# Order of the projection pairs in the second sequence half of a fused RG-LRU, differential-attention and memory-attention layer

A Trainium2 kernel in Tile, reviewed for correctness before it was run.

## The reference

~~~python
import math
import jax, jax.numpy as jnp
from jax import lax
import numpy as np
D_MODEL = 1024
BATCH = 1
SEQ = 2048
DEPTH = 1
N_MEM = 256
RMS_EPS = 1e-6
RG_HEADS = 8
RG_HEAD_DIM = 64
RG_W = RG_HEADS * RG_HEAD_DIM
CONV_WIDTH = 4
LRU_C = 8.0
DA_HEADS = 4
DA_HEAD_DIM = 64
DA_V_DIM = 2 * DA_HEAD_DIM
DA_W = DA_HEADS * DA_V_DIM
LAYER_INDEX = 1
LAMBDA_INIT = 0.8 - 0.6 * math.exp(-0.3 * (LAYER_INDEX - 1))
Q_BLOCK = 128
XA_HEADS = 4
XA_HEAD_DIM = 128
XA_W = XA_HEADS * XA_HEAD_DIM
D_MIX = RG_W + DA_W + XA_W
IN_SPLITS = [RG_W, RG_W,
             DA_HEADS * 2 * DA_HEAD_DIM, DA_HEADS * 2 * DA_HEAD_DIM,
             DA_W, DA_W,
             XA_W, XA_W]
D_IN = sum(IN_SPLITS)
kernel_name = "hymba_style_rglru_diffattn_memxattn_layer"
def rms_norm(x, g, eps=RMS_EPS):
    xf = x.astype(jnp.float32)
    y = xf * lax.rsqrt(jnp.mean(xf * xf, axis=-1, keepdims=True) + eps)
    return (y * g.astype(jnp.float32)).astype(x.dtype)
def causal_depthwise_conv(x, w, b):
    s = x.shape[1]
    xp = jnp.pad(x, ((0, 0), (CONV_WIDTH - 1, 0), (0, 0)))
    y = b
    for k in range(CONV_WIDTH):
        y = y + w[k] * xp[:, k:k + s]
    return y
def rg_lru(xc, w_rg_a, b_rg_a, w_rg_x, b_rg_x, lru_lambda):
    b_, s, _ = xc.shape
    xh = xc.reshape(b_, s, RG_HEADS, RG_HEAD_DIM)
    r = jax.nn.sigmoid(jnp.einsum('bshi,hij->bshj', xh, w_rg_a)
                       + b_rg_a.reshape(RG_HEADS, RG_HEAD_DIM))
    i = jax.nn.sigmoid(jnp.einsum('bshi,hij->bshj', xh, w_rg_x)
                       + b_rg_x.reshape(RG_HEADS, RG_HEAD_DIM))
    r = r.reshape(b_, s, RG_W).astype(jnp.float32)
    i = i.reshape(b_, s, RG_W).astype(jnp.float32)
    log_a = -LRU_C * r * jax.nn.softplus(-lru_lambda.astype(jnp.float32))
    a = jnp.exp(log_a)
    mult = jnp.sqrt(jnp.maximum(1.0 - jnp.exp(2.0 * log_a), 0.0))
    u = mult * (i * xc.astype(jnp.float32))
    def combine(c1, c2):
        a1, b1 = c1
        a2, b2 = c2
        return a1 * a2, a2 * b1 + b2
    _, h = lax.associative_scan(combine, (a, u), axis=1)
    return h.astype(xc.dtype)
def diff_attention(q, k, v, lam):
    s = q.shape[1]
    scale = DA_HEAD_DIM ** -0.5
    q1, q2 = q[..., 0, :], q[..., 1, :]
    k1, k2 = k[..., 0, :], k[..., 1, :]
    outs = []
    for blk in range(s // Q_BLOCK):
        q0, kend = blk * Q_BLOCK, (blk + 1) * Q_BLOCK
        mask = (q0 + jnp.arange(Q_BLOCK))[:, None] >= jnp.arange(kend)[None, :]
        s1 = jnp.einsum('bqhd,bkhd->bhqk', q1[:, q0:kend], k1[:, :kend]).astype(jnp.float32) * scale
        s2 = jnp.einsum('bqhd,bkhd->bhqk', q2[:, q0:kend], k2[:, :kend]).astype(jnp.float32) * scale
        p1 = jax.nn.softmax(jnp.where(mask, s1, -jnp.inf), axis=-1)
        p2 = jax.nn.softmax(jnp.where(mask, s2, -jnp.inf), axis=-1)
        p = (p1 - lam * p2).astype(v.dtype)
        outs.append(jnp.einsum('bhqk,bkhe->bqhe', p, v[:, :kend]))
    return jnp.concatenate(outs, axis=1)
def mem_cross_attention(q, km, vm):
    sc = jnp.einsum('bshd,bmhd->bhsm', q, km).astype(jnp.float32) * (XA_HEAD_DIM ** -0.5)
    p = jax.nn.softmax(sc, axis=-1).astype(vm.dtype)
    return jnp.einsum('bhsm,bmhd->bshd', p, vm)
def setup_inputs(seed: int = 0) -> dict:
    key = jax.random.key(seed)
    ks = jax.random.split(key, 24)
    f32 = jnp.float32
    nrm = lambda k, shp, sc: jax.random.normal(k, shp, f32) * sc
    a0 = jax.random.uniform(ks[10], (RG_W,), f32, 0.9, 0.999)
    base = a0 ** (1.0 / LRU_C)
    lru_lambda = jnp.log(base / (1.0 - base))
    return {
        "x": nrm(ks[0], (BATCH, SEQ, D_MODEL), 1.0),
        "mem": nrm(ks[1], (BATCH, N_MEM, D_MODEL), 1.0),
        "g_pre": 1.0 + nrm(ks[2], (D_MODEL,), 0.02),
        "g_mem": 1.0 + nrm(ks[3], (D_MODEL,), 0.02),
        "w_in": nrm(ks[4], (D_MODEL, D_IN), D_MODEL ** -0.5),
        "w_mem_kv": nrm(ks[5], (D_MODEL, 2 * XA_W), D_MODEL ** -0.5),
        "conv_w": nrm(ks[6], (CONV_WIDTH, RG_W), CONV_WIDTH ** -0.5),
        "conv_b": nrm(ks[7], (RG_W,), 0.01),
        "w_rg_a": nrm(ks[8], (RG_HEADS, RG_HEAD_DIM, RG_HEAD_DIM), RG_HEAD_DIM ** -0.5),
        "b_rg_a": nrm(ks[9], (RG_W,), 0.01),
        "w_rg_x": nrm(ks[11], (RG_HEADS, RG_HEAD_DIM, RG_HEAD_DIM), RG_HEAD_DIM ** -0.5),
        "b_rg_x": nrm(ks[12], (RG_W,), 0.01),
        "lru_lambda": lru_lambda,
        "lambda_q1": nrm(ks[13], (DA_HEAD_DIM,), 0.1),
        "lambda_k1": nrm(ks[14], (DA_HEAD_DIM,), 0.1),
        "lambda_q2": nrm(ks[15], (DA_HEAD_DIM,), 0.1),
        "lambda_k2": nrm(ks[16], (DA_HEAD_DIM,), 0.1),
        "g_subln": 1.0 + nrm(ks[17], (DA_V_DIM,), 0.02),
        "w_out": nrm(ks[18], (D_MIX, D_MODEL), D_MIX ** -0.5),
        "g_post": 1.0 + nrm(ks[19], (D_MODEL,), 0.02),
    }
def reference(x, mem, g_pre, g_mem, w_in, w_mem_kv, conv_w, conv_b, w_rg_a, b_rg_a,
              w_rg_x, b_rg_x, lru_lambda, lambda_q1, lambda_k1, lambda_q2, lambda_k2,
              g_subln, w_out, g_post):
    b_, s, _ = x.shape
    memn = rms_norm(mem, g_mem)
    km, vm = jnp.split(memn @ w_mem_kv, 2, axis=-1)
    km = km.reshape(b_, N_MEM, XA_HEADS, XA_HEAD_DIM)
    vm = vm.reshape(b_, N_MEM, XA_HEADS, XA_HEAD_DIM)
    lam = (jnp.exp(jnp.sum(lambda_q1.astype(jnp.float32) * lambda_k1.astype(jnp.float32)))
           - jnp.exp(jnp.sum(lambda_q2.astype(jnp.float32) * lambda_k2.astype(jnp.float32)))
           + LAMBDA_INIT)
    for _ in range(DEPTH):
        hn = rms_norm(x, g_pre)
        proj = hn @ w_in
        cuts = np.cumsum(IN_SPLITS)[:-1].tolist()
        rg_x, rg_g, da_q, da_k, da_v, da_g, xa_q, xa_g = jnp.split(proj, cuts, axis=-1)
        xc = causal_depthwise_conv(rg_x, conv_w, conv_b)
        y_rg = rg_lru(xc, w_rg_a, b_rg_a, w_rg_x, b_rg_x, lru_lambda) * jax.nn.silu(rg_g)
        q = da_q.reshape(b_, s, DA_HEADS, 2, DA_HEAD_DIM)
        k = da_k.reshape(b_, s, DA_HEADS, 2, DA_HEAD_DIM)
        v = da_v.reshape(b_, s, DA_HEADS, DA_V_DIM)
        o = diff_attention(q, k, v, lam)
        o = rms_norm(o, g_subln) * (1.0 - LAMBDA_INIT)
        y_da = o.reshape(b_, s, DA_W) * jax.nn.silu(da_g)
        oc = mem_cross_attention(xa_q.reshape(b_, s, XA_HEADS, XA_HEAD_DIM), km, vm)
        y_xa = oc.reshape(b_, s, XA_W) * jax.nn.silu(xa_g)
        y = jnp.concatenate([y_rg, y_da, y_xa], axis=-1) @ w_out
        x = x + rms_norm(y, g_post)
    return x
_first_inputs = setup_inputs
def setup_inputs(seed=0):
    import zlib
    import numpy as np
    out = dict(_first_inputs(seed))
    spreads = {}
    factors = {}
    for name, (base, spread) in spreads.items():
        noise = np.random.default_rng([zlib.crc32(name.encode()), seed]).standard_normal(out[name].shape)
        drawn = base * np.exp(spread * noise) if base else spread * noise
        out[name] = __import__('jax').numpy.asarray(drawn.astype(out[name].dtype))
    for name, factor in factors.items():
        out[name] = (out[name] * factor).astype(out[name].dtype)
    return out
_narrow_inputs = setup_inputs
def setup_inputs(seed=0):
    out = dict(_narrow_inputs(seed))
    wider = {'g_mem': 12.0,
     'b_rg_a': 12.0,
     'b_rg_x': 12.0,
     'lambda_k1': 3.19,
     'g_subln': 6.05,
     'g_post': 4.51}
    for name, times in wider.items():
        mean = out[name].mean()
        out[name] = (mean + times * (out[name] - mean)).astype(out[name].dtype)
    return out
_drawn_inputs = setup_inputs
def setup_inputs(seed=0):
    import zlib
    import numpy as np
    out = dict(_drawn_inputs(seed))
    spreads = {}
    factors = {'b_rg_a': 4.003, 'b_rg_x': 3.154, 'lambda_k2': 2.775}
    for name, (base, spread) in spreads.items():
        noise = np.random.default_rng([zlib.crc32(name.encode()), seed]).standard_normal(out[name].shape)
        drawn = base * np.exp(spread * noise) if base else spread * noise
        out[name] = __import__('jax').numpy.asarray(drawn.astype(out[name].dtype))
    for name, factor in factors.items():
        out[name] = (out[name] * factor).astype(out[name].dtype)
    return out
~~~

## The kernel before

This version deadlocked:

~~~text
DeadlockException: Deadlock detected!
Tile kv_12401 (needed by I-12402, InstDMACopy from kernel.py::512) is waiting for a slot of tag 'big' of pool 'big' (bufs=6); all of that tag's slots are held by kv_10469, kv_10899, wout_11586, wout_11587, wout_11832, wout_11833.
Tile xapt_12026 (needed by I-12027, InstTensorCopy from kernel.py::434) is waiting for a slot of tag 'f4' of pool 'p4' (bufs=7); all of that tag's slots are held by km_11484, wo_11866, wo_11870, xap_11918, yg_11827, yg_11858, yg_12001.
Tile yraw_12433 (needed by I-12434, InstDMACopy from kernel.py::765) is waiting for a slot of tag 'raw' of pool 'praw' (bufs=3); all of that tag's slots are held by yraw_12096, yraw_12177, yraw_12410.
If the tiles on a line above must be live at the same time, raise bufs= for their tag or give some of them another tag.
  line 884, in kernel: with _tile.TileContext(nc) as tc:
~~~

~~~python
import math
from contextlib import ExitStack
import concourse.bass as bass
import concourse.tile as tile
from concourse import mybir
from concourse._compat import with_exitstack
from concourse.masks import make_identity
F32 = mybir.dt.float32
F32R = mybir.dt.float32r
AF = mybir.ActivationFunctionType
ALU = mybir.AluOpType
AX = mybir.AxisListType
D = 1024
SEQ = 2048
KB = D // 128
CH = 512
NCH = SEQ // CH
NT = SEQ // 128
NMEM = 256
EPS = 1e-6
LAMBDA_INIT = 0.8 - 0.6 * math.exp(-0.3 * 0.0)
XA_SCALE = 128.0 ** -0.5
DA_SCALE = 0.125
NEG = -1e30
PACE = ((3.08, 5.93, 2.17), (2.8, 6.45, 2.2), (2.22, 8.21, 2.08))
S_GAP, SS_WAIT = 1.2, 6.25
XT_GAP, X1W = 1, 3.17
SQ0, SQ1, SQ_GAP = 0.1, 1.12, 1.39
RGW, XAW, XAT = 5.0, 1.77, 6.23
PRIO, PRS, PRX, PRN, PRM, PRR = 1000, 500, 500, 60, 261, -200
N_E = 12
PAIRS = (
    [("qk", h, (8 + h, 12 + h)) for h in (0, 1)]
    + [("v", 0, (16, 17)), ("g", 0, (20, 21))]
    + [("qk", h, (8 + h, 12 + h)) for h in (2, 3)]
    + [("v", 1, (18, 19)), ("g", 1, (22, 23))]
    + [("xa", h, (28 + h, 24 + h)) for h in range(4)]
    + [("rg", b, (b, 4 + b)) for b in range(4)]
)
ORDER_A = (0, 2, 3, 12, 1, 8, 4, 6, 13, 7, 9, 14, 10, 15, 11, 5)
ORDER_B = (0, 2, 12, 3, 8, 1, 13, 9, 4, 6, 14, 7, 10, 5, 15, 11)
MEM_PAIRS = [(0, 1), (2, 3), (4, 5), (6, 7)]
V_GPRE, V_GMEM, V_CW = 0, 8, 16
V_CB, V_BA, V_BX, V_LRU, V_SUB, V_N = 16, 20, 24, 28, 32, 49
@with_exitstack
def hybrid_layer(
    ctx: ExitStack,
    tc: tile.TileContext,
    x: bass.AP,
    mem: bass.AP,
    w_in: bass.AP,
    w_mem: bass.AP,
    w_out: bass.AP,
    w_rg: bass.AP,
    vecs: bass.AP,
    lams: bass.AP,
    g_post: bass.AP,
    out: bass.AP,
):
    nc = tc.nc
    PS = bass.MemoryType.PSUM
    const = ctx.enter_context(tc.tile_pool(name="const", bufs=1))
    tiny = ctx.enter_context(tc.tile_pool(name="tiny", bufs=3))
    big = ctx.enter_context(tc.tile_pool(name="big", bufs=6))
    pe = ctx.enter_context(tc.tile_pool(name="pe", bufs=N_E))
    pw = ctx.enter_context(tc.tile_pool(name="pw", bufs=6))
    p4 = ctx.enter_context(tc.tile_pool(name="p4", bufs=7))
    praw = ctx.enter_context(tc.tile_pool(name="praw", bufs=3))
    pt_p = ctx.enter_context(tc.tile_pool(name="pt", bufs=2))
    p2 = ctx.enter_context(tc.tile_pool(name="p2", bufs=9))
    psM = ctx.enter_context(tc.tile_pool(name="psM", bufs=2, space=PS))
    psS = ctx.enter_context(tc.tile_pool(name="psS", bufs=3, space=PS))
    psO = ctx.enter_context(tc.tile_pool(name="psO", bufs=1, space=PS))
    psT = ctx.enter_context(tc.tile_pool(name="psT", bufs=2, space=PS))
    dr = ctx.enter_context(tc.tile_pool(name="dr", bufs=1, space=bass.MemoryType.DRAM))
    def f4(name, shape=(128, 1024), dt=F32, pool=p4):
        return pool.tile(list(shape), dt, tag="f4", name=name)
    def f2(name, shape=(128, 516), dt=F32, pool=p2):
        return pool.tile(list(shape), dt, tag="f2", name=name)
    def bigt(name, shape, dt=F32R):
        return big.tile(list(shape), dt, tag="big", name=name)
    def ps_m(name, shape=(128, 512)):
        return psM.tile(list(shape), F32, tag="M", name=name)
    def ps_s(name, shape=(128, 512)):
        return psS.tile(list(shape), F32, tag="S", name=name)
    def ps_o(name, shape=(128, 512)):
        return psO.tile(list(shape), F32, tag="O", name=name)
    def ps_t(name, shape=(128, 512)):
        return psT.tile(list(shape), F32, tag="T", name=name)
    def asf(ap):
        return ap.bitcast(F32)
    QD = [[dr.tile([2, 3, 64, CH], F32, name=f"QD{h}{c}") for c in range(NCH)] for h in range(4)]
    KD = [[dr.tile([2, 2, 64, CH], F32, name=f"KD{h}{c}") for c in range(NCH)] for h in range(4)]
    VD = [[dr.tile([128, 2, 4, 128], F32, name=f"VD{h}{c}") for c in range(NCH)] for h in range(4)]
    GD = [[dr.tile([128, CH], F32, name=f"GD{h}{c}") for c in range(NCH)] for h in range(4)]
    KMD = dr.tile([4, 128, 4, 256], F32, name="KMD")
    RGD = dr.tile([4, 128, 2, 256], F32, name="RGD")
    YD = [[dr.tile([4, 128, 4, 128], F32, name=f"YD{g}{c}") for c in range(NCH)] for g in range(3)]
    ident = const.tile([128, 128], F32, name="ident")
    ones_r = const.tile([128, 128], F32R, name="ones_r")
    cmask = const.tile([128, 128], F32, name="cmask")
    vec = const.tile([128, V_CW], F32, name="vec")
    vec2 = const.tile([128, V_N - V_CW], F32, name="vec2")
    lam_in = f2("lam_in", (128, 4, 64))
    lam_s = f2("lam_s", (128, 2, 64))
    sp = const.tile([128, 6, 4], F32, name="sp")
    nlam = const.tile([128, 1], F32, name="nlam")
    epsb = const.tile([128, 1], F32, name="epsb")
    nsp8 = const.tile([128, 4], F32, name="nsp8")
    nsp16 = const.tile([128, 4], F32, name="nsp16")
    gsub = const.tile([128, 1], F32, name="gsub")
    tinyb = const.tile([128, 1], F32, name="tinyb")
    nbias = const.tile([128, 8], F32, name="nbias")
    carry = const.tile([128, 4], F32, name="carry")
    halo = const.tile([128, 4, 3], F32, name="halo")
    def setup():
        nc.scalar.preload_act_table_set("natural_log_exp_and_others")
        nc.scalar.dma_start(vec, vecs[:, 0:V_CW])
        make_identity(nc, ident)
        nc.gpsimd.memset(cmask, 0.0)
        nc.gpsimd.affine_select(
            out=cmask, in_=cmask, pattern=[[-1, 128]], compare_op=ALU.is_ge,
            fill=NEG, base=0, channel_multiplier=1)
        nc.vector.memset(epsb, EPS)
        nc.vector.memset(tinyb, 1e-37)
        nc.vector.tensor_scalar(ones_r, ident, 0.0, 1.0, op0=ALU.mult, op1=ALU.add)
    def setup2():
        nc.sync.dma_start(lam_in, lams.unsqueeze(0).to_broadcast([128, 4, 64]))
        nc.sync.dma_start(vec2, vecs[:, V_CW:V_N])
        s = lam_s
        d = sp[:, 0, 0:2]
        lv = lam_in.rearrange("p (a b) d -> p a b d", b=2)
        nc.vector.tensor_mul(s, lv[:, :, 0, :], lv[:, :, 1, :])
        nc.vector.tensor_reduce(out=d, in_=s, op=ALU.add, axis=AX.X)
        nc.scalar.activation(d, d, AF.Exp)
        nc.vector.tensor_sub(nlam, d[:, 1:2], d[:, 0:1])
        nc.vector.tensor_scalar_add(nlam, nlam, -LAMBDA_INIT)
        L = vec2[:, V_LRU:V_LRU + 4]
        neg, ab, z, s1, s2, acc = (sp[:, i, :] for i in range(6))
        nc.vector.tensor_scalar_mul(neg, L, -1.0)
        nc.vector.tensor_max(ab, L, neg)
        nc.scalar.activation(z, ab, AF.Exp, scale=-1.0)
        nc.vector.tensor_scalar_add(s1, z, 2.0)
        nc.vector.reciprocal(s1, s1)
        nc.vector.tensor_mul(s1, s1, z)
        nc.vector.tensor_mul(s2, s1, s1)
        nc.vector.memset(acc, 2.0 / 15)
        for n in (13, 11, 9, 7, 5, 3, 1):
            nc.vector.tensor_mul(acc, acc, s2)
            nc.vector.tensor_scalar_add(acc, acc, 2.0 / n)
        nc.vector.tensor_mul(acc, acc, s1)
        nc.vector.tensor_scalar_max(neg, neg, 0.0)
        nc.vector.tensor_add(acc, acc, neg)
        nc.vector.tensor_scalar_mul(nsp8, acc, -8.0)
        nc.vector.tensor_scalar_mul(nsp16, acc, -16.0)
        nc.vector.tensor_scalar_mul(nbias, vec2[:, V_BA:V_BA + 8], -1.0)
        nc.vector.tensor_scalar_mul(gsub, vec2[:, V_SUB:V_SUB + 1], 1.0 - LAMBDA_INIT)
    now = [0.0]
    streams = []
    def mm(o, w, xx, start, stop):
        nc.tensor.matmul(o, w, xx, start=start, stop=stop)
        now[0] += max(o.free_size(), 256) / 2400.0
    def transpose(o, i):
        nc.tensor.transpose(o, i, ident)
        now[0] += 0.109
    def spawn(gen, delay=0.0):
        streams.append([now[0] + delay, gen])
    def store(fn, delay):
        def go():
            fn()
            return
            yield
        spawn(go(), delay)
    def pump():
        busy = True
        while busy:
            busy = False
            for st in list(streams):
                if st[0] <= now[0]:
                    d = next(st[1], None)
                    if d is None:
                        streams.remove(st)
                    else:
                        st[0] = now[0] + d
                    busy = True
    def drain(cond=None):
        pump()
        while streams and not (cond is not None and cond()):
            now[0] = max(now[0], min(st[0] for st in streams))
            pump()
    def split_weight(raw, hi, lo, eng=nc.gpsimd):
        nc.scalar.copy(hi, raw)
        eng.tensor_sub(lo, raw, asf(hi))
    def mm3(o, wh, wl, xh, xl, first, last):
        mm(o, wh, xh, first, False)
        mm(o, wl, xh, False, False)
        mm(o, wh, xl, False, last)
    def rsqrt_mean(r, ss, n, eng=nc.gpsimd):
        v = tiny.tile(list(r.shape), F32, tag="rsv", name="rsv")
        t = tiny.tile(list(r.shape), F32, tag="rst", name="rst")
        eng.tensor_scalar(v, ss, 1.0 / n, EPS, op0=ALU.mult, op1=ALU.add)
        nc.scalar.activation(r, v, AF.Ln)
        nc.scalar.activation(r, r, AF.Exp, scale=-0.5)
        eng.tensor_mul(t, r, r)
        eng.tensor_mul(t, t, v)
        eng.tensor_scalar(t, t, -0.5, 1.5, op0=ALU.mult, op1=ALU.add)
        eng.tensor_mul(r, r, t)
    def sigmoid(o, z, nb=0.0):
        nc.scalar.activation(o, z, AF.Exp, scale=-1.0, bias=nb)
        nc.scalar.activation(o, o, AF.Ln, bias=1.0)
        nc.scalar.activation(o, o, AF.Exp, scale=-1.0)
    def norm_rows(tiles, eng=nc.gpsimd):
        for _ in norm_steps(tiles, 0.0, eng):
            pass
    def norm_steps(tiles, gap, eng=nc.gpsimd):
        n = len(tiles)
        ss = tiny.tile([128, n, 2], F32, tag="ss", name="ss")
        for i, row in enumerate(tiles):
            for j, p in enumerate(row):
                junk = f2("junk", (128, 512))
                nc.scalar.activation(junk, p, AF.Square, accum_out=ss[:, i, j:j + 1])
                yield gap
        r = tiny.tile([128, n], F32, tag="rs", name="rs")
        with tc.high_priority(offset=2000):
            eng.tensor_add(r, ss[:, :, 0], ss[:, :, 1])
            rsqrt_mean(r, r, D, eng)
            for i, row in enumerate(tiles):
                for p in row:
                    nc.vector.tensor_scalar_mul(p, p, r[:, i:i + 1])
    def transpose_norm(tiles, dst, gcol):
        n = len(tiles)
        per = 4 // n
        for k0 in range(0, KB, per):
            t = ps_t("xt", (128, per, n, 128))
            for kb in range(k0, k0 + per):
                for i in range(n):
                    transpose(t[:, kb - k0, i, :], tiles[i][kb // 4][:, (kb % 4) * 128:(kb % 4) * 128 + 128])
            with tc.high_priority(offset=2000):
                for kb in range(k0, k0 + per):
                    tf = t[:, kb - k0].rearrange("p a b -> p (a b)")
                    g = vec[:, gcol + kb:gcol + kb + 1]
                    nc.scalar.activation(dst[0][:, kb, :], tf, AF.Copy, scale=g)
                    nc.vector.scalar_tensor_tensor(dst[1][:, kb, :], tf, g, asf(dst[0][:, kb, :]),
                                                   op0=ALU.mult, op1=ALU.subtract)
            yield XT_GAP
    wsrc = [w_mem[i] for i in range(16)] + [w_in[4 * p + i] for p in (*ORDER_A, *ORDER_B) for i in range(4)]
    wraw, wcv = {}, {}
    def w_load(*ids):
        for i in ids:
            if i < len(wsrc):
                wraw[i] = praw.tile([128, 512], F32, tag="raw", name="wraw")
                nc.sync.dma_start(wraw[i], wsrc[i])
    def w_conv(*ids, eng=nc.gpsimd):
        for i in ids:
            if i < len(wsrc):
                w = wcv[i] = f4("wp", (128, 2, 2, 256), F32R, pw)
                split_weight(wraw.pop(i), w[:, 0].rearrange("p a b -> p (a b)"),
                             w[:, 1].rearrange("p a b -> p (a b)"), eng)
                if i >= 16:
                    w_load(i + 3)
                elif i % 2 and i < 9:
                    w_pair(i + 7)
    def w_pair(i):
        t = f4("wraw2", (128, 2, 512))
        nc.sync.dma_start(t, w_mem[i:i + 2].rearrange("i p c -> p i c"))
        wraw[i], wraw[i + 1] = t[:, 0, :], t[:, 1, :]
    def load_rows(src, n, name):
        ts = []
        for i in range(n):
            row = [f2(name, (128, 512), pool=pe) for _ in range(2)]
            for j in range(2):
                nc.sync.dma_start(row[j], src[i * 128:(i + 1) * 128, j * 512:(j + 1) * 512])
            ts.append(row)
        return ts
    def new_hnT(c):
        hnT[c] = [bigt(f"hnT{c}{l}", (128, KB, CH)) for l in range(2)]
    def prep_x(c, rows, wait=6.0):
        if wait:
            yield from norm_steps(rows, SQ1 if c else SQ0)
            yield wait
        new_hnT(c)
        yield from transpose_norm(rows, hnT[c], V_GPRE)
        ready.add(c)
    hnT = {}
    ready = set()
    stored = set()
    setup()
    mrows = load_rows(mem, 2, "memx")
    w_pair(0)
    w_pair(2)
    xr0 = load_rows(x, 4, "xrow")
    w_pair(4)
    w_pair(6)
    xb = bigt("xrows", (128, 4, 2, 512), F32)
    xr1 = [[xb[:, i, j, :] for j in range(2)] for i in range(4)]
    mT = bigt("memT", (128, 2, KB, NMEM))
    memT = [mT[:, 0], mT[:, 1]]
    norm_rows(mrows, nc.vector)
    for _ in transpose_norm(mrows, memT, V_GMEM):
        pass
    w_conv(0, 1, 2, 3)
    kmh = f4("kmh", (128, 4, NMEM), F32R)
    kml = f4("kml", (128, 4, NMEM), F32R)
    spawn(prep_x(0, xr0))
    store(setup2, 90.0)
    def store_km(i, ts):
        for j, t in enumerate(ts):
            if i == 0:
                nc.sync.dma_start(KMD[:, :, j, :].rearrange("h p m -> p h m"), asf(t))
            else:
                for m in range(2):
                    nc.sync.dma_start(KMD[:, :, 2 + j, m * 128:m * 128 + 128].rearrange("h p e -> p h e"),
                                      asf(t)[:, m, :].rearrange("p (h e) -> p h e", e=128))
    for p in range(4):
        i0 = 4 * p
        if p == 2:
            vmh = f4("vmh", (128, 2, 512), F32R)
            vml = f4("vml", (128, 2, 512), F32R)
            w_load(16, 17, 18)
            for i in range(4):
                nc.sync.dma_start(xb[:, i].rearrange("p a b -> p (a b)"), x[CH + i * 128:CH + (i + 1) * 128, :])
            spawn(prep_x(1, xr1, X1W))
        for half in range(2):
            o = ps_m("kv", (128, 256))
            for kb in range(KB):
                w = wcv[i0 + kb // 2]
                if p < 2:
                    cs = slice(half * 128, half * 128 + 128)
                    mm3(o, w[:, 0, kb % 2, cs], w[:, 1, kb % 2, cs],
                        memT[0][:, kb, :], memT[1][:, kb, :], kb == 0, kb == KB - 1)
                else:
                    tk = slice(half * 128, half * 128 + 128)
                    mm3(o, memT[0][:, kb, tk], memT[1][:, kb, tk], w[:, 0, kb % 2, :], w[:, 1, kb % 2, :],
                        kb == 0, kb == KB - 1)
                if half == 1 and kb in (1, 3):
                    w_conv(i0 + 6 + kb // 2)
                pump()
            if p < 2:
                hi, lo = kmh[:, 2 * p + half, :], kml[:, 2 * p + half, :]
            else:
                cs = slice((p - 2) * 256, (p - 2) * 256 + 256)
                hi, lo = vmh[:, half, cs], vml[:, half, cs]
            nc.scalar.copy(hi, o)
            nc.vector.tensor_sub(lo, o, asf(hi))
            if half == 0:
                w_conv(i0 + 4, i0 + 5)
            elif p % 2:
                store(lambda i=p - 1, ts=(kmh, kml) if p == 1 else (vmh, vml): store_km(i, ts), 4.0)
    state = {}
    def ev_qk(h, c, which, o):
        t = f4("qkhl", (128, 2, CH), F32R)
        if which == 0:
            nc.scalar.activation(t[:, 0], o, AF.Copy, scale=DA_SCALE)
            nc.vector.scalar_tensor_tensor(t[:, 1], o, DA_SCALE, asf(t[:, 0]), op0=ALU.mult, op1=ALU.subtract)
        else:
            nc.scalar.copy(t[:, 0], o)
            nc.vector.tensor_sub(t[:, 1], o, asf(t[:, 0]))
        def st():
            for k in range(2):
                rows = asf(t[k * 64:(k + 1) * 64])
                dst = (QD, KD)[which][h][c][k]
                nc.sync.dma_start(dst[0:2].rearrange("l r t -> r l t"), rows)
                if which == 0:
                    nc.sync.dma_start(dst[2], rows[:, 0, :])
        store(st, 3.0)
    def ev_v(hp, c, half, o):
        t = f4("vhl", (128, 2, 2, 2, 128), F32R)
        ov = o.rearrange("p (t h d) -> p h t d", t=2, h=2)
        for hh in range(2):
            nc.scalar.copy(t[:, 0, hh], ov[:, hh])
            nc.vector.tensor_sub(t[:, 1, hh], ov[:, hh], asf(t[:, 0, hh]))
        def st():
            for hh in range(2):
                nc.sync.dma_start(VD[2 * hp + hh][c][:, :, 2 * half:2 * half + 2, :], asf(t[:, :, hh]))
        store(st, 3.0)
    def ev_g(hp, c, half, o):
        t = f2("gs", (128, CH))
        sigmoid(t, o)
        nc.vector.tensor_mul(t, o, t)
        store(lambda: nc.sync.dma_start(GD[2 * hp + half][c], t), 4.0)
    def store_y(g, k, c, y):
        nc.sync.dma_start(YD[g][c][:, :, k, :].rearrange("t p k -> p t k"),
                          y.rearrange("p (t k) -> p t k", k=128))
    def load_km(h):
        t = f4("km", (128, 4, 256), F32R)
        nc.sync.dma_start(asf(t), KMD[h])
        return t
    def ev_xa(h, c, which, o):
        if which == 0:
            if c % 2 == 0:
                state["km"] = load_km(h)
            sg = f2("xag", (128, CH))
            sigmoid(sg, o)
            nc.vector.tensor_mul(sg, o, sg)
            state["xag"] = sg
            return
        sg = state.pop("xag")
        q = f4("xaq", (128, 2, CH), F32R)
        nc.scalar.copy(q[:, 0], o)
        nc.vector.tensor_sub(q[:, 1], o, asf(q[:, 0]))
        spawn(xa_steps(h, c, q, sg, state["km"]), XAW)
    def xa_steps(h, c, q, sg, km):
        kmh, kml, vmh, vml = (km[:, i, :] for i in range(4))
        P = f4("xap", (128, 4, 256))
        nm = tiny.tile([128, 4], F32, tag="xam", name="xam")
        l = tiny.tile([128, 4], F32, tag="xal", name="xal")
        for j in range(2):
            s = ps_s("xas", (128, 2, 256))
            for b in range(2):
                i = 2 * j + b
                ts = slice(i * 128, i * 128 + 128)
                mm3(s[:, b, :], q[:, 0, ts], q[:, 1, ts], kmh, kml, True, True)
            js = slice(2 * j, 2 * j + 2)
            with tc.high_priority(offset=PRX):
                nc.vector.tensor_reduce(out=nm[:, js], in_=s, op=ALU.max, axis=AX.X)
                nc.vector.tensor_scalar_mul(nm[:, js], nm[:, js], -XA_SCALE)
                for b in range(2):
                    i = 2 * j + b
                    nc.scalar.activation(P[:, i, :], s[:, b, :], AF.Exp, scale=XA_SCALE,
                                         bias=nm[:, i:i + 1], accum_out=l[:, i:i + 1])
        nc.vector.reciprocal(l, l)
        for i in range(4):
            nc.gpsimd.tensor_scalar(P[:, i, :], P[:, i, :], l[:, i:i + 1], 1.0, op0=ALU.mult, op1=ALU.mult)
        yield XAT
        o = None
        for m in range(2):
            es = slice(m * 128, m * 128 + 128)
            t = ps_t("xat")
            for i in range(4):
                transpose(t[:, i * 128:(i + 1) * 128], P[:, i, m * 128:(m + 1) * 128])
            hl = f4("xapt", (128, 2, CH), F32R)
            hi, lo = hl[:, 0, :], hl[:, 1, :]
            with tc.high_priority(offset=PRX):
                nc.scalar.copy(hi, t)
                nc.vector.tensor_sub(lo, t, asf(hi))
            yield 2.0
            if o is None:
                o = ps_s("xao")
            mm3(o, vmh[:, es], vml[:, es], hi, lo, m == 0, m == 1)
        nc.vector.tensor_mul(sg, o, sg)
        store(lambda: store_y(2, h, c, sg), 3.0)
    def rg_weights():
        raw = f4("rgraw", (128, 1024))
        nc.sync.dma_start(raw, w_rg)
        hl = [f4(n, (128, 4, 256), F32R) for n in ("rgh", "rgl")]
        split_weight(raw, *(t.rearrange("p a b -> p (a b)") for t in hl))
        def st():
            for j, t in enumerate(hl):
                nc.sync.dma_start(RGD[:, :, j, :].rearrange("b p m -> p b m"), asf(t))
        store(st, 9.0)
    def ev_rg(b, c, which, o):
        if which == 0:
            if c % 2 == 0:
                state["rgw"] = f2("rgw", (128, 2, 2, 128), F32R)
                nc.sync.dma_start(asf(state["rgw"]).rearrange("p a b c -> p a (b c)"), RGD[b])
            xr = f2("xr")
            if c == 0:
                nc.gpsimd.memset(xr[:, 0:3], 0.0)
            else:
                nc.gpsimd.tensor_copy(xr[:, 0:3], halo[:, b, :])
            nc.scalar.copy(xr[:, 3:515], o)
            if c < NCH - 1:
                nc.gpsimd.tensor_copy(halo[:, b, :], xr[:, 512:515])
            xc = f2("xc")
            cw = 4 * b
            nc.vector.tensor_scalar(xc[:, 0:CH], xr[:, 0:CH], vec2[:, cw:cw + 1], vec2[:, V_CB + b:V_CB + b + 1],
                                    op0=ALU.mult, op1=ALU.add)
            for k in range(1, 4):
                nc.vector.scalar_tensor_tensor(xc[:, 0:CH], xr[:, k:k + CH], vec2[:, cw + k:cw + k + 1],
                                               xc[:, 0:CH], op0=ALU.mult, op1=ALU.add)
            xh = f4("xchl", (128, 2, CH), F32R)
            nc.vector.tensor_copy(xh[:, 0], xc[:, 0:CH])
            nc.gpsimd.tensor_sub(xh[:, 1], xc[:, 0:CH], asf(xh[:, 0]))
            state["xc"] = xc, xh
            return
        xc, xh = state.pop("xc")
        gs = f2("rgg", (128, CH))
        sigmoid(gs, o)
        nc.vector.tensor_mul(gs, o, gs)
        spawn(rg_gates(b, c, xc, xh, gs, state["rgw"]), RGW)
    def rg_gates(b, c, xc, xh, gs, w):
        ri = f4("ri", (128, 2, CH))
        for g in range(2):
            o = ps_s("rgo")
            mm3(o, w[:, 0, g, :], w[:, 1, g, :], xh[:, 0], xh[:, 1], True, True)
            with tc.high_priority(offset=PRX):
                sigmoid(ri[:, g, :], o, nbias[:, 4 * g + b:4 * g + b + 1])
            yield 0.6
        with tc.high_priority(offset=PRR):
            r, i = ri[:, 0, :], ri[:, 1, :]
            a = f2("rga", (128, CH))
            nc.scalar.activation(a, r, AF.Exp, scale=nsp8[:, b:b + 1])
            nc.scalar.activation(r, r, AF.Exp, scale=nsp16[:, b:b + 1])
            nc.gpsimd.tensor_mul(i, i, xc[:, 0:CH])
            nc.vector.tensor_scalar(r, r, 1.0, 1.0, op0=ALU.min, op1=ALU.subtract)
            nc.scalar.activation(r, r, AF.Ln, scale=-1.0, bias=tinyb)
            nc.scalar.activation(r, r, AF.Exp, scale=0.5)
            nc.gpsimd.tensor_mul(i, i, r)
            nc.vector.tensor_tensor_scan(r, a, i, 0.0 if c == 0 else carry[:, b:b + 1], op0=ALU.mult, op1=ALU.add)
            if c < NCH - 1:
                nc.gpsimd.tensor_copy(carry[:, b:b + 1], r[:, CH - 1:CH])
            nc.vector.tensor_mul(r, r, gs)
        store(lambda: store_y(0, b, c, r), 11.0)
    room = {"kv": 2, "e": 0}
    kt, vt, kready = {}, {}, {}
    probs = {}
    done = set()
    normed = set()
    def has(kind, idx, part):
        return (kind, idx, part) in stored
    def keys(h, c, t):
        nc.sync.dma_start(asf(t), KD[h][c].rearrange("c l r t -> (l r) c t"))
    def kv_stream():
        for h in range(4):
            while room["kv"] < 1 or not has("qk", h, 0) or not has("v", h // 2, 0) or (h == 3 and "b" not in state):
                yield 0.5
            room["kv"] -= 1
            t = bigt("kv", (128, 4, 1024))
            kt[h, 0] = [t[:, i, :].rearrange("p (c t) -> p c t", c=2) for i in range(2)]
            vt[h, 0] = [t[:, 2 + i, :].rearrange("p (l t e) -> p l t e", l=2, t=4) for i in range(2)]
            for i in range(2):
                keys(h, i, kt[h, 0][i])
                nc.sync.dma_start(asf(vt[h, 0][i]), VD[h][i])
            kready[h, 0] = now[0] + 7.0
        for h in range(4):
            while not has("qk", h, 1) or not has("v", h // 2, 1):
                yield 0.5
            for what in range(2):
                while room["kv"] < 1:
                    yield 0.5
                room["kv"] -= 1
                t = bigt("kv", (128, 4, 1024))
                if what == 0:
                    kt[h, 1] = [t[:, i, :].rearrange("p (c t) -> p c t", c=2) for i in range(4)]
                    for i in range(4):
                        keys(h, i, kt[h, 1][i])
                    kready[h, 1] = now[0] + 7.0
                else:
                    vt[h, 1] = [t[:, i, :].rearrange("p (l t e) -> p l t e", l=2, t=4) for i in range(4)]
                    for i in range(4):
                        nc.sync.dma_start(asf(vt[h, 1][i]), VD[h][i])
    def load_q2(h, qb):
        t = f2("q2", (128, 2, 2, 128), F32R)
        cs = slice((qb % 4) * 128, (qb % 4) * 128 + 128)
        for ab in range(2):
            nc.sync.dma_start(asf(t[:, ab]), QD[h][qb // 4][:, ab:ab + 2, :, cs].rearrange("c l r t -> (l r) c t"))
        return t
    def pace(i):
        return PACE[0 if "b" not in state else 2 if state["kind"] == "out" else 1][i]
    def s_stream(jobs):
        q2s = {}
        def q2_load(i):
            if i < 2 * len(jobs) and i not in q2s:
                h, pr = jobs[i // 2]
                if has("qk", h, pr // 4):
                    q2s[i] = load_q2(h, 2 * pr + i % 2)
        due = now[0]
        for ij, (h, pr) in enumerate(jobs):
            while 2 * ij not in q2s:
                q2_load(2 * ij)
                yield 0.5
            while kready.get((h, pr // 4), 1e9) > now[0]:
                yield 0.5
            due = max(due, now[0] - 3.0)
            ks = kt[h, pr // 4]
            P = []
            for b in range(2):
                qb = 2 * pr + b
                q2_load(2 * ij + b)
                q2 = q2s.pop(2 * ij + b)
                q2_load(2 * ij + b + 1)
                kend = (qb + 1) * 128
                nk = (kend + 511) // 512
                nm = tiny.tile([128, 2, nk], F32, tag="nm", name="nm")
                l = tiny.tile([128, 2, nk], F32, tag="l", name="l")
                e = {}
                for kc in range(nk):
                    w = min(512, kend - 512 * kc)
                    while room["e"] < 2:
                        yield 0.4
                    room["e"] -= 2
                    for c in range(2):
                        e[kc, c] = f2("e", (128, 512), pool=pe)
                        s = ps_s("s")
                        for ab in range(2):
                            mm(s[:, 0:w], q2[:, ab, c, :], ks[kc][:, c, 0:w], ab == 0, ab == 1)
                        with tc.high_priority(offset=PRS):
                            if kc == nk - 1:
                                nc.vector.tensor_add(s[:, w - 128:w], s[:, w - 128:w], cmask)
                            nc.vector.tensor_reduce(out=nm[:, c, kc:kc + 1], in_=s[:, 0:w], op=ALU.max, axis=AX.X,
                                                    negate=True)
                            nc.scalar.activation(e[kc, c][:, 0:w], s[:, 0:w], AF.Exp, bias=nm[:, c, kc:kc + 1],
                                                 accum_out=l[:, c, kc:kc + 1])
                        due += pace(0)
                        yield max(S_GAP, due - now[0])
                with tc.high_priority(offset=PRN):
                    f = tiny.tile([128, 2, nk], F32, tag="f", name="f")
                    if nk == 1:
                        nc.vector.reciprocal(f, l)
                        nc.vector.tensor_mul(f[:, 1, :], f[:, 1, :], nlam)
                    else:
                        m = tiny.tile([128, 2, 1], F32, tag="m", name="m")
                        r = tiny.tile([128, 2, 1], F32, tag="r", name="r")
                        nc.vector.tensor_reduce(out=m, in_=nm, op=ALU.min, axis=AX.X)
                        nc.vector.tensor_sub(f, m.to_broadcast([128, 2, nk]), nm)
                        nc.scalar.activation(f, f, AF.Exp)
                        nc.vector.tensor_mul(l, l, f)
                        nc.vector.tensor_reduce(out=r, in_=l, op=ALU.add, axis=AX.X)
                        nc.vector.reciprocal(r, r)
                        nc.vector.tensor_mul(r[:, 1, :], r[:, 1, :], nlam)
                        nc.vector.tensor_mul(f, f, r.to_broadcast([128, 2, nk]))
                    for kc in range(nk):
                        w = min(512, kend - 512 * kc)
                        e1, e2 = (e[kc, c][:, 0:w] for c in range(2))
                        nc.gpsimd.tensor_scalar(e2, e2, f[:, 1, kc:kc + 1], 1.0, op0=ALU.mult, op1=ALU.mult)
                        nc.vector.scalar_tensor_tensor(e1, e1, f[:, 0, kc:kc + 1], e2, op0=ALU.mult, op1=ALU.add)
                P.append([e[kc, 0] for kc in range(nk)])
                room["e"] += nk
            probs[h, pr] = now[0] + pace(1), P
            if pr == 7:
                room["kv"] += 1
    def t_stream(jobs):
        for h, pr in jobs:
            while (h, pr) not in probs or probs[h, pr][0] > now[0] or (h, pr // 4) not in vt:
                yield 0.4
            while not has("g", h // 2, pr // 4):
                yield 0.5
            _, P = probs.pop((h, pr))
            vs = vt[h, pr // 4]
            o = ps_o("o", (128, 256))
            prev = None
            def pv(kp, hi, lo):
                for k in range(2):
                    kb = 2 * kp + k
                    last = kb == 2 * pr + 1
                    cs = slice(k * 256, k * 256 + (128 if last else 256))
                    ot = o[:, 128:256] if last else o
                    v = vs[kb // 4]
                    mm3(ot, v[:, 0, kb % 4, :], v[:, 1, kb % 4, :], hi[:, cs], lo[:, cs], kb == 0, last)
            for kp in range(pr + 1):
                t = ps_t("pt")
                hl = pt_p.tile([128, 2, 512], F32R, tag="pt", name="pthl")
                hi, lo = hl[:, 0, :], hl[:, 1, :]
                n = 0
                for k in range(2):
                    kb = 2 * kp + k
                    ks = slice((kb % 4) * 128, (kb % 4) * 128 + 128)
                    for b in range(2):
                        if kb <= 2 * pr + b:
                            transpose(t[:, n:n + 128], P[b][kb // 4][:, ks])
                            n += 128
                with tc.high_priority(offset=PRIO):
                    nc.scalar.copy(hi[:, 0:n], t[:, 0:n])
                    nc.vector.tensor_sub(lo[:, 0:n], t[:, 0:n], asf(hi[:, 0:n]))
                if kp % 2 == 1 or kp == pr:
                    room["e"] += 2
                if prev is not None:
                    pv(*prev)
                prev = kp, hi, lo
                yield pace(2)
            pv(*prev)
            done.add((h, pr))
            if pr in (3, 7):
                room["kv"] += 1
            A = f2("oa", (128, 2, 256))
            gt = f2("gt", (128, 256))
            c, j = divmod(pr, 2)
            nc.sync.dma_start(gt, GD[h][c][:, j * 256:j * 256 + 256])
            nc.scalar.copy(A[:, 0, :], o)
            nc.gpsimd.tensor_mul(A[:, 1, :], A[:, 0, :], A[:, 0, :])
            B = f2("sq", (128, 2, 256), F32R)
            nc.scalar.copy(B[:, 0, :], A[:, 1, :])
            nc.gpsimd.tensor_sub(B[:, 1, :], A[:, 1, :], asf(B[:, 0, :]))
            nc.gpsimd.tensor_mul(A[:, 0, :], A[:, 0, :], gt)
            spawn(subln(h, pr, A, B), SS_WAIT)
            yield 0.5
    def subln(h, pr, A, B):
        c, j = divmod(pr, 2)
        s = ps_t("ss", (128, 256))
        mm(s, ones_r, B[:, 0, :], True, False)
        mm(s, ones_r, B[:, 1, :], False, True)
        r = A[:, 1, :]
        nc.scalar.activation(r, s, AF.Ln, scale=1.0 / 128, bias=epsb)
        nc.scalar.activation(r, r, AF.Exp, scale=-0.5)
        nc.vector.scalar_tensor_tensor(r, A[:, 0, :], gsub, r, op0=ALU.mult, op1=ALU.mult)
        yield 3.0
        nc.sync.dma_start(YD[1][c][2 * j:2 * j + 2, :, h, :].rearrange("t p k -> p t k"),
                          r.rearrange("p (t k) -> p t k", k=128))
        normed.add((h, pr))
    def project(chunks, i0, order, hooks):
        for p, (kind, idx, cols) in enumerate(PAIRS[n] for n in order):
            state["kind"] = kind
            ip = i0 + 4 * p
            for u in range(4):
                hooks.get((p, u), lambda: None)()
                c, half = chunks[u // 2], u % 2
                while c not in ready:
                    drain(lambda: c in ready)
                o = ps_m("ip")
                hh, hl = hnT[c]
                steps = []
                for kb in range(KB):
                    w = wcv[ip + kb // 2]
                    if kind == "v":
                        for t in range(2):
                            tk = slice((2 * half + t) * 128, (2 * half + t + 1) * 128)
                            ot = o[:, t * 256:(t + 1) * 256]
                            steps.append((t, kb, ot, hh[:, kb, tk], hl[:, kb, tk], w[:, 0, kb % 2, :],
                                          w[:, 1, kb % 2, :]))
                    else:
                        cs = slice(half * 128, half * 128 + 128)
                        steps.append((0, kb, o, w[:, 0, kb % 2, cs], w[:, 1, kb % 2, cs], hh[:, kb, :], hl[:, kb, :]))
                steps.sort(key=lambda s: s[:2])
                for t, kb, ot, wh, wl, xh, xl in steps:
                    mm3(ot, wh, wl, xh, xl, kb == 0, kb == KB - 1)
                    if u == 3 and kb in (1, 3) and t == (kind == "v"):
                        w_conv(ip + 6 + kb // 2)
                    pump()
                with tc.high_priority(offset=PRM):
                    {"qk": ev_qk, "v": ev_v, "g": ev_g, "xa": ev_xa, "rg": ev_rg}[kind](idx, c, half, o)
                if u < 2:
                    w_conv(ip + 4 + u)
            store(lambda k=(kind, idx, chunks[0] // 2): stored.add(k), 5.0)
    def load_x(c):
        return load_rows(x[c * CH:(c + 1) * CH, :], 4, "xrow")
    jobs = [(h, pr) for h in range(4) for pr in range(4)] + [(h, pr) for h in range(4) for pr in range(4, 8)]
    def start_attention():
        room["e"] = N_E
        spawn(kv_stream())
        spawn(s_stream(jobs))
        spawn(t_stream(jobs))
    xn = {}
    def next_x():
        drain(lambda: all(job in done for job in jobs[:12]))
        room["e"] -= 8
        room["kv"] -= 2
        xn[2] = load_x(2)
        xb = bigt("xrows", (128, 4, 2, 512), F32)
        xn[3] = [[xb[:, i, j, :] for j in range(2)] for i in range(4)]
        for i in range(4):
            t0 = 3 * CH + i * 128
            nc.sync.dma_start(xb[:, i].rearrange("p a b -> p (a b)"), x[t0:t0 + 128, :])
        for c in (2, 3):
            spawn(norm_steps(xn[c], SQ_GAP), 6.0 if c == 2 else 20.0)
    def prep_next(c):
        yield from prep_x(c, xn.pop(c), False)
        if c == 2:
            room["e"] += 8
        else:
            room["kv"] += 1
    def start_b():
        state["b"] = True
        room["kv"] += 1
        spawn(prep_next(3))
    project((0, 1), 16, ORDER_A, {
        (1, 0): rg_weights,
        (2, 0): start_attention,
        (13, 0): next_x,
        (15, 2): lambda: spawn(prep_next(2)),
    })
    wout, grans = {}, {}
    def y_granule(tt, grp):
        g = f4("yg", (128, 2, 4, 128), F32R)
        raw = praw.tile([128, 512], F32, tag="raw", name="yraw")
        nc.sync.dma_start(raw, YD[grp][tt // 4][tt % 4])
        split_weight(raw, g[:, 0].rearrange("p a b -> p (a b)"), g[:, 1].rearrange("p a b -> p (a b)"))
        return g
    def load_wout(grp):
        if grp == 1:
            t = [[f4("wo", (128, D), F32R, pw if kb < 3 else p4) for kb in range(4)] for _ in range(2)]
        else:
            bt = [bigt("wout", (128, 4, D)) for _ in range(2)]
            t = [[b[:, kb, :] for kb in range(4)] for b in bt]
        for kb in range(4):
            raw = f4("woraw")
            nc.sync.dma_start(raw, w_out[4 * grp + kb])
            for j in range(2):
                cs = slice(j * 512, (j + 1) * 512)
                split_weight(raw[:, cs], t[0][kb][:, cs], t[1][kb][:, cs], nc.vector if j else nc.gpsimd)
        wout[grp] = t
    def last_pair():
        grans[0, 0] = y_granule(0, 0)
        load_wout(0)
    project((2, 3), 80, ORDER_B, {(0, 0): start_b, (15, 2): last_pair})
    def y_ready(tt, grp):
        return grp != 1 or all((h, tt // 2) in normed for h in range(4))
    state["kind"] = "out"
    grans[0, 2] = y_granule(0, 2)
    load_wout(2)
    if y_ready(0, 1):
        grans[0, 1] = y_granule(0, 1)
    load_wout(1)
    gp = [f2("gp", (128, 512)) for _ in range(2)]
    for j in range(2):
        nc.sync.dma_start(gp[j], g_post[j * 512:(j + 1) * 512].unsqueeze(0).to_broadcast([128, 512]))
    GRP = (0, 2, 1)
    def get_y(tt, grp):
        if (tt, grp) not in grans:
            drain(lambda: y_ready(tt, grp))
            grans[tt, grp] = y_granule(tt, grp)
        return grans[tt, grp]
    for tt in range(NT):
        res = f4("res")
        ss = tiny.tile([128, 2], F32, tag="oss", name="oss")
        os = [None, None]
        order = [(half, grp) for half in range(2) for grp in GRP] if tt else \
                [(half, grp) for grp in GRP for half in range(2)]
        for half, grp in order:
            cs = slice(half * 512, half * 512 + 512)
            g, wt = get_y(tt, grp), wout[grp]
            if os[half] is None:
                os[half] = ps_m("po")
            o = os[half]
            for kb in range(4):
                mm3(o, g[:, 0, kb, :], g[:, 1, kb, :], wt[0][kb][:, cs], wt[1][kb][:, cs],
                    grp == GRP[0] and kb == 0, grp == GRP[2] and kb == 3)
                pump()
            if half == 1:
                del grans[tt, grp]
                if tt + 1 < NT and y_ready(tt + 1, grp):
                    grans[tt + 1, grp] = y_granule(tt + 1, grp)
            if grp == GRP[2]:
                junk = f2("junk", (128, 512))
                nc.scalar.activation(junk, o, AF.Square, accum_out=ss[:, half:half + 1])
                nc.vector.tensor_mul(res[:, cs], o, gp[half])
        r = tiny.tile([128, 1], F32, tag="r3", name="r3")
        xt = f4("xres")
        nc.sync.dma_start(xt, x[tt * 128:(tt + 1) * 128, :])
        nc.vector.tensor_add(ss[:, 0:1], ss[:, 0:1], ss[:, 1:2])
        rsqrt_mean(r, ss[:, 0:1], D, nc.vector)
        for j in range(2):
            cs = slice(j * 512, (j + 1) * 512)
            nc.vector.scalar_tensor_tensor(res[:, cs], res[:, cs], r, xt[:, cs], op0=ALU.mult, op1=ALU.add)
            if tt == NT - 1:
                nc.sync.dma_start(out[tt * 128:(tt + 1) * 128, cs], res[:, cs])
        if tt < NT - 1:
            nc.sync.dma_start(out[tt * 128:(tt + 1) * 128, :], res)
def kernel(**inputs):
    import numpy as _np
    import concourse.bacc as _bacc
    import concourse.tile as _tile
    from concourse import mybir as _mybir
    from concourse.bass_utils import run_bass_kernel_spmd as _run
    a = {k: _np.asarray(v) for k, v in inputs.items()}
    def pieces(w, pairs):
        w = w.reshape(4, 2, 128, -1, 128)
        return _np.stack([
            w[:, :, :, list(p), :].transpose(0, 2, 1, 3, 4).reshape(4, 128, 512) for p in pairs
        ]).reshape(-1, 128, 512)
    def cols(v, n):
        return v.reshape(n, 128).T
    w_rg = _np.zeros((128, 4, 2, 128), _np.float32)
    for g, w in enumerate((a["w_rg_a"], a["w_rg_x"])):
        for b in range(4):
            for hh in range(2):
                s = slice(64 * hh, 64 * hh + 64)
                w_rg[s, b, g, s] = w[2 * b + hh]
    vecs = _np.concatenate([
        cols(a["g_pre"], 8), cols(a["g_mem"], 8),
        a["conv_w"].reshape(4, 4, 128).transpose(2, 1, 0).reshape(128, 16),
        cols(a["conv_b"], 4), cols(a["b_rg_a"], 4), cols(a["b_rg_x"], 4),
        cols(a["lru_lambda"], 4), cols(a["g_subln"], 1)], axis=1)
    lams = _np.stack([a["lambda_q1"], a["lambda_k1"], a["lambda_q2"], a["lambda_k2"]])
    feeds = [
        ("x", a["x"].reshape(SEQ, D)),
        ("mem", a["mem"].reshape(NMEM, D)),
        ("w_in", pieces(a["w_in"], [p[2] for p in PAIRS])),
        ("w_mem", pieces(a["w_mem_kv"], MEM_PAIRS)),
        ("w_out", a["w_out"].reshape(12, 128, D)),
        ("w_rg", w_rg.reshape(128, 1024)),
        ("vecs", vecs),
        ("lams", lams),
        ("g_post", a["g_post"]),
    ]
    nc = _bacc.Bacc("TRN2", target_bir_lowering=False, num_devices=1)
    arrays, args = {}, []
    for name, v in feeds:
        v = _np.ascontiguousarray(v)
        arrays[f"in_{name}_dram"] = v
        args.append(nc.dram_tensor(f"in_{name}_dram", v.shape, _mybir.dt.from_np(v.dtype),
                                   kind="ExternalInput").ap())
    args.append(nc.dram_tensor("out_0_dram", (SEQ, D), _mybir.dt.from_np(_np.dtype("float32")),
                               kind="ExternalOutput").ap())
    with _tile.TileContext(nc) as tc:
        with tc.manual_schedule(engines={mybir.EngineType.PE}):
            hybrid_layer(tc, *args)
    r = _run(nc, [arrays], core_ids=[0])
    return r.results[0]["out_0_dram"].reshape(1, SEQ, D)
~~~

## The change

The layer interleaves input projections, three mixer branches and the output projection on a hand-ordered PE stream, with slot pools sized close to the limit. The new `ORDER_B` runs the last recurrent pair and the last memory-attention pair before the head-3 query/key pair, as `ORDER_A` already does. Memory attention for head 3 then finishes while projections still run, and its `f4` tiles are gone before the output weights and y granules need those slots. Head 3's later keys are the last ones attention asks for, so their projection can come last.

~~~diff
--- before.py
+++ after.py
@@ -37,9 +37,9 @@
     + [("xa", h, (28 + h, 24 + h)) for h in range(4)]
     + [("rg", b, (b, 4 + b)) for b in range(4)]
 )
 ORDER_A = (0, 2, 3, 12, 1, 8, 4, 6, 13, 7, 9, 14, 10, 15, 11, 5)
-ORDER_B = (0, 2, 12, 3, 8, 1, 13, 9, 4, 6, 14, 7, 10, 5, 15, 11)
+ORDER_B = (0, 2, 12, 3, 8, 1, 13, 9, 4, 6, 14, 7, 10, 15, 11, 5)
 MEM_PAIRS = [(0, 1), (2, 3), (4, 5), (6, 7)]
 V_GPRE, V_GMEM, V_CW = 0, 8, 16
 V_CB, V_BA, V_BX, V_LRU, V_SUB, V_N = 16, 20, 24, 28, 32, 49
 @with_exitstack
~~~

## The check

The check is the build for the chip, then a run in the instruction-level simulator with its race detector on. The run must end, and the outputs must be finite and agree with the reference within bounds. The ways it can end:

A. it passes
B. a data race: two accesses to the same memory (SBUF, PSUM or DRAM) that nothing orders, a PSUM bank conflict among them
C. a semaphore race: a wait that different increments can meet, or an increment or clear that is not ordered with a wait and can change what the wait sees
D. deadlock or hang: instructions wait on each other for ever, whether the build finds the cycle, the simulator stops, or the run times out
E. NaN or inf turns up in an output or on the way
F. wrong values: finite, but they differ from the reference by more than the check allows
G. a read of memory that was never written or still holds another tile's data, or an access out of bounds
H. the build refuses the kernel: no space, an operand or instruction that the hardware rules do not allow, or a check of the builder such as low-precision accumulation
I. the chip stops the program with an error

## The review, before the run

**The old cycle.** The reported holders of `f4` were km, xap, two `wo` and three `yg`, seven of seven. The `xapt` tile was traced inside the output phase. PE order is fixed, so PE stood at the `xao` matmuls waiting for `xapt`, while the `yg` tiles could be freed only by later PE matmuls. The `big` and `praw` lines followed from that stall.

**`f4` of p4 (7 slots), new order.**
- Pair 15 is now qk3. The last `xa_steps` is spawned at the end of pair 14.
- It takes about 1.77 + 1.28 + 6.23 + 0.44 + 2 + 0.64 + 0.44 + 2 + 0.64 ≈ 15.4 µs of `now`. Pair 15 has at least 4 × 5.12 = 20.5 µs of its own matmuls, so xa ends before the output phase.
- At hook `(15, 2)` the worst case is km, xap, one xapt, one `qkhl`, `yg` and `woraw`: 6.
- At the last step of `load_wout(1)`: three `yg`, `qkhl` of u=3, `woraw` and two `wo`: exactly 7. The `qkhl` needs only its store DMAs, so it cannot close a cycle with PE.
- Steady output phase: three `yg`, two `wo`, `res` and `xres`: 7. Each next granule is traced after `del grans[tt, grp]`, behind the old one's last matmul.
- New neighbour xa2 → rg3: km, xap, xapt and xchl make 4. `ri` comes after xa2 is done.

**`big` (6 slots).** During B there are four `hnT` and two kv tiles. `load_wout(0)` at `(15, 2)` follows the last use of `hnT[2]`, and `load_wout(2)` follows the last use of `hnT[3]`. That ends at four `wout` plus two kv. `s_stream` and `t_stream` raise `room["kv"]` only after the last traced use of K or V, so the total stays at 6.

**Late qk3.** `stored.add` runs 5.0 after pair 15, behind the 3.0 store of the last `qkhl`, so `KD[3]` and `QD[3]` are written in trace order before they are read. The old message shows the next kv tile (12401) wanted well after the projection end (about 11827). The spacing of the kv ids fits head 2 still holding both slots, so head 3 is not starved. `q2_load` skips and retries when the pair is not stored. The polling in `kv_stream` therefore ends, and `drain` has runnable streams.

**`f2` of p2 (9 slots).** At rg3 u=0: xag, rgw, xr, xc, two q2, A and B make 8. In the output phase: two gp, two q2, A, B, gt and junk make 8. An overlapping earlier A/B pair would replace junk and give 9.

**Other pools.** In pw, the four `wp` of pair 15 are finished before six `wo` replace them. No weight loads remain when `yraw` uses praw. The `room["e"]` returns match what is taken; pr=4 takes 12 and gives back 6 + 6. The PSUM tags keep their old pattern.

**Handoffs.** `wsrc` is built from `ORDER_B`, so weights follow the order. `state["km"]`, `state["rgw"]`, `xc` and `xag` are passed into the generators at spawn. Halo and carry are per block `b`, so reordering blocks is harmless.

**DRAM order.** `y_granule` for groups 0 and 2 has no readiness check. tt=8 is the first to read chunk 2, long after the rg3 and xa3 stores are traced. The change moves those stores earlier.

**Numerics and PSUM.** The arithmetic is untouched. Accumulation groups start with `start=True` in their own tile. The `xas` groups that share a bank run one after another, which the Trainium skill's PSUM page allows, since a first matmul clears only the has_written bits, not finished data. The cap `ALU.min` and `tinyb` keep the Ln argument positive.

**Least trust.** The `f4` count around `load_wout(1)` and the first output tile, which reaches 7 with no spare slot. If some xa tile outlived pair 15, the old cycle could return; the timing sum says it does not.

A 0.83, B 0.02, C 0.01, D 0.09, E 0.01, F 0.02, G 0.01, H 0.01, I 0.00

Forecast: A.

## The result

The version read memory that it had not written, or went out of bounds.

~~~text
RuntimeError: Attempt to read data for sbuf tensor nlam_184 (id: 14) accessed memory that's uninitialized
~~~

## The repair

A later version passed the same check. Against the failing version:

~~~diff
--- before.py
+++ after.py
@@ -302,7 +302,7 @@
     kmh = f4("kmh", (128, 4, NMEM), F32R)
     kml = f4("kml", (128, 4, NMEM), F32R)
     spawn(prep_x(0, xr0))
-    store(setup2, 90.0)
+    store(setup2, 45.0)
     def store_km(i, ts):
         for j, t in enumerate(ts):
             if i == 0:
~~~

## Why

**The fault.** `nlam` is written only in `setup2`, by `nc.vector.tensor_sub(nlam, d[:, 1:2], d[:, 0:1])` and the add after it. `setup2` is not called in line. `store(setup2, 90.0)` makes it a stream that `pump` runs once the modelled clock `now[0]` has advanced 90 µs. The first reader is in `s_stream`, in the `nk == 1` branch: `nc.vector.tensor_mul(f[:, 1, :], f[:, 1, :], nlam)`. Nothing in `s_stream` waits for `setup2`. Its conditions concern stored projections, `kready` and `room`.

**When the write is traced.** At the `store` call only the 16 transposes of `mem` have been counted: 16 × 0.109 = 1.74. So `setup2` is due at about 91.7.

**When the first read is traced.**
- The memory projection adds 4 × 2 × 24 × 256/2400 = 20.5.
- The transposes of x chunks 0 and 1 add 2 × 32 × 0.109 = 7.0, which brings `now` to 29.2.
- The two pairs before hook `(2, 0)` add 2 × 20.5 = 41, so `start_attention` comes at about 70. A `drain` wait for chunk 1 adds roughly 2 by hand count.
- `stored.add` for v0 comes 5.0 later, and `kready` 7.0 after that. With polling the clock is at about 85.
- For h=0, pr=0, b=0 there is one key chunk and two maps. `due` starts 3.0 behind `now` and gains 3.08 per map, so the block's scores end about 3 to 4 µs later.

The first read of `nlam` is therefore traced at about 87 to 89, some 3 µs before `setup2`. Tile derives dependencies from the order in which accesses are traced. It sees a read with no earlier write, so no edge makes the read wait for the value. The simulator then meets unwritten bytes and reports `nlam_184`.

**Why it appears now.** `ORDER_A`, the delay and `s_stream` are the same in the version before. All of this is traced before `ORDER_B` affects any instruction. The earlier version stopped at the build with a deadlock, so no simulator had run it. The new `ORDER_B` let the build finish and exposed an older fault; it did not cause it.

**The repair.** `store(setup2, 45.0)` makes `setup2` due at about 46.7, while pair 0 is projected and before `start_attention` at about 70. The write is now traced first, and Tile orders the read behind it. This is a cure: the scale is really computed before use. The repair is that one line and the version passed, with `ORDER_B` left as it was, which agrees with `ORDER_B` not being the cause of this error.

The ordering still rests on the modelled clock rather than on a condition. Running `setup2` to completion before `start_attention`, or having `s_stream` test a flag, would tie it down (not run).

**Other outputs of `setup2`.** At 90.0 these seem to have been in time. The first reader of `vec2` is `ev_rg` in pair 3, at no less than 29.2 + 3 × 20.5 + 5.1 ≈ 95.8. `gsub` is read only after g0 is stored, which is also past 91.7.

**Not settled.** The message names the tensor, not the reading instruction, so the first trip is inferred from the count. By the same count block b=1 would read after about 94, behind the write. The `drain` wait is an estimate.

## On a chip

By the code, yes: nothing would make the first `tensor_mul` with `nlam` wait for `setup2`, so the second softmax map of head 0's first query block would be scaled by whatever bytes SBUF held, most likely giving wrong values in those rows, probably without an error. This rests on the kernel's code and its trace order; no chip run is shown.

## The review in hindsight

The conclusion of the review's slot work on `f4`, `big` and qk3 was borne out: the build no longer deadlocked, and the passing version keeps this `ORDER_B`. The miss is in what it took as already proven.

"**Handoffs.**" lists `state["km"]`, `state["rgw"]`, `xc`, `xag`, halo and carry, but not the constants that `setup2` writes: `nlam`, `gsub`, `nbias`, `nsp8`, `nsp16` and `vec2`. "The arithmetic is untouched" is true of the edit, but it takes the code outside the edited line as working. The version before had stopped at the build, so nothing in it had been simulated. G was given 0.01.

The review already added up `now` for the xa steps and compared it with pair 15. The same sum applied to `store(setup2, 90.0)` would have shown the fault before any run: due at about 91.7, against a first `nlam` read at about 87 to 89. A search for every `spawn` and `store` whose callee writes on-chip tiles, followed by the question of what its readers wait for, leads to that line, since `s_stream` has no condition on `setup2`.

## What to carry to other kernels

When a version failed at the build, its run-time behaviour is untested; a change that clears the build error calls for a check of the whole kernel, not only of the edited line. Where code is traced by generators on a modelled clock, add up the clock for each delayed writer and for its first reader. Tile orders a read only behind writes traced before it, so a setup step placed by a delay alone can be traced after its use.
